# A change to a kernel

A Trainium2 kernel in Tile. Each change is traced through the code before it is run; then its result is given, and at the end why.

## The inputs

From the reference program:

~~~python
D_MODEL = 1024
BATCH = 1
SEQ = 512
DEPTH = 2
HEAD_DIM = 64
GRID_W = 64
Q_BLOCK = 128
EPS = 1e-6
NEG_BIG = -1e30
F_MIN = 1e-6
A_HEADS = 6
A_KV_HEADS = 2
ROPE_THETA = 10000.0
B_HEADS = 4
B_KEY_DIM = 64
B_CHUNK = 64
C_HEADS = 6
C_KV_HEADS = 2
C_BRANCHES = ((128, 1), (512, 4), (2048, 16))
D_FF = 2816
CONV_W = 3
A_W = A_HEADS * HEAD_DIM
B_W = B_HEADS * HEAD_DIM
B_K = B_HEADS * B_KEY_DIM
C_W = C_HEADS * HEAD_DIM
MIX_W = A_W + B_W + C_W
SPLITS = (A_W, A_KV_HEADS * HEAD_DIM, A_KV_HEADS * HEAD_DIM,
          B_K, B_K, B_K, B_W, B_W,
          C_W, C_KV_HEADS * HEAD_DIM, C_KV_HEADS * HEAD_DIM)
IN_W = sum(SPLITS)
kernel_name = "hybrid_parallel_rope_hgrn2_dilated_encoder"
_drawn_inputs = setup_inputs
def setup_inputs(seed: int = 0) -> dict:
    key = jax.random.key(seed)
    ks = jax.random.split(key, 20)
    nrm = lambda k, shape, s: jax.random.normal(k, shape, jnp.float32) * s
    return {
        "x": nrm(ks[0], (BATCH, SEQ, D_MODEL), 1.0),
        "c": nrm(ks[1], (BATCH, D_MODEL), 1.0),
        "w_ada": nrm(ks[2], (DEPTH, D_MODEL, 6 * D_MODEL), D_MODEL ** -0.5),
        "b_ada": nrm(ks[3], (DEPTH, 6 * D_MODEL), 0.01),
        "norm_g": 1.0 + nrm(ks[4], (DEPTH, 2, D_MODEL), 0.01),
        "w_in": nrm(ks[5], (DEPTH, D_MODEL, IN_W), D_MODEL ** -0.5),
        "a_q_norm": 1.0 + nrm(ks[6], (DEPTH, HEAD_DIM), 0.01),
        "a_k_norm": 1.0 + nrm(ks[7], (DEPTH, HEAD_DIM), 0.01),
        "b_lb": nrm(ks[8], (2, DEPTH, B_K), 0.5),
        "b_out_norm": 1.0 + nrm(ks[9], (DEPTH, HEAD_DIM), 0.01),
        "c_q_norm": 1.0 + nrm(ks[10], (DEPTH, HEAD_DIM), 0.01),
        "c_k_norm": 1.0 + nrm(ks[11], (DEPTH, HEAD_DIM), 0.01),
        "w_out": nrm(ks[12], (DEPTH, MIX_W, D_MODEL), MIX_W ** -0.5),
        "w_up": nrm(ks[13], (DEPTH, D_MODEL, 2 * D_FF), D_MODEL ** -0.5),
        "conv_w": nrm(ks[14], (DEPTH, CONV_W, 2 * D_FF), CONV_W ** -0.5),
        "conv_b": nrm(ks[15], (DEPTH, 2 * D_FF), 0.01),
        "w_down": nrm(ks[16], (DEPTH, D_FF, D_MODEL), D_FF ** -0.5),
    }
def setup_inputs(seed=0):
    import zlib
    import numpy as np
    out = dict(_drawn_inputs(seed))
    spreads = {}
    factors = {'norm_g': 4.774,
     'a_q_norm': 8.0,
     'a_k_norm': 8.0,
     'b_out_norm': 8.0,
     'c_q_norm': 8.0,
     'c_k_norm': 8.0,
     'conv_b': 7.222}
    for name, (base, spread) in spreads.items():
        noise = np.random.default_rng([zlib.crc32(name.encode()), seed]).standard_normal(out[name].shape)
        drawn = base * np.exp(spread * noise) if base else spread * noise
        out[name] = __import__('jax').numpy.asarray(drawn.astype(out[name].dtype))
    for name, factor in factors.items():
        out[name] = (out[name] * factor).astype(out[name].dtype)
    return out
~~~

## The kernel

This version passes the check below. Parts that the changes do not touch are left out, as marked.

~~~python
from contextlib import ExitStack
import numpy as np
import concourse.bass as bass
import concourse.tile as tile
from concourse import mybir
from concourse.masks import make_identity
from concourse._compat import with_exitstack
F32 = mybir.dt.float32
F32R = mybir.dt.float32r
BF16 = mybir.dt.bfloat16
U8 = mybir.dt.uint8
AF = mybir.ActivationFunctionType
ALU = mybir.AluOpType
AX = mybir.AxisListType
PSUM = bass.MemoryType.PSUM
P = 128
L = 2
D = 1024
KT = 8
S = 512
TT = 4
HD = 64
EPS = 1e-6
F_MIN = 1e-6
BIG = 1e30
DFF = 2816
NFF = DFF // P
LEVELS = (128, 64, 32, 16)
BASE = 8
def _cols(a):
    a = a.reshape(a.shape[:-1] + (-1, P))
    return np.moveaxis(a, -1, 0)
def _fm(w, cols):
    k = w.shape[0] // P
    out = np.stack([w[:, c] for c in cols])
    return out.reshape(len(cols), k, P, P).transpose(0, 2, 1, 3).reshape(len(cols), P, k * P)
def _tm(w, cols):
    out = np.stack([w[:, c] for c in cols])
    nb = len(cols)
    return out.reshape(nb, 4, 2, P, 512).transpose(0, 1, 3, 2, 4).reshape(nb, 4, P, 1024)
def _consts():
    half = HD // 2
# ... lines 43 to 55 left out
    mult = (d <= 64).astype(np.int64) + ((d <= 256) & (d % 4 == 0)) + ((d <= 1024) & (d % 16 == 0))
# ... lines 57 to 61 left out
    same = s // BASE == tk // BASE
# ... lines 63 to 72 left out
def _arrange(i):
# ... lines 74 to 97 left out
    o["gains"] = np.stack([np.stack([np.concatenate([np.tile(f[a][l], 6), np.tile(f[b][l], 2)])
                                     for a, b in (("a_q_norm", "a_k_norm"), ("c_q_norm", "c_k_norm"))]) for l in range(L)])
    o["lb"] = f["b_lb"].reshape(2, L, 4, 64).transpose(0, 3, 1, 2).reshape(P, L, 4)
    o["gout"] = np.tile(f["b_out_norm"].T, (2, 1))
    o.update(_consts())
    return {k: np.ascontiguousarray(v) for k, v in o.items()}
def interleave(procs, seq=None, log=None):
    live = {n: [0.0, g, sp] for n, (g, sp) in procs.items()}
    seq = iter(seq or "")
    while live:
        want = next(seq, None)
        names = sorted(live, key=lambda n: (n != want, live[n][0]))
        for n in names:
            e = live[n]
            try:
                c = next(e[1])
            except StopIteration:
                del live[n]
                break
            if c is not None:
                if log is not None:
                    log.append(n)
                e[0] += c / e[2]
                break
        else:
            raise RuntimeError("every process waits")
LOG = [[], []]
K = dict(
    speed=[(1.0, 1.0, 1.0, 0.3), (1.0, 1.0, 1.0, 0.3)],
    order=["a v c f0 q0 f1 g0 f2 q1 f3 g1", "a v c f0 q0 f1 g0 f2 q1 f3 g1"],
    seq=[None, None],
    tq0=["mm mm sc sc"] * 2, tv=["hg hg tp tp"] * 2, tq1=["mm mm hg hg"] * 2,
    side0=[1, 1, 1, 1, 1, 1, 1, 1], lside=3,
    wpri=1000, wpri0=1, xq=(), raw=3, ada=2, pb=4, hd=3, he=4, nx=0,
)
@with_exitstack
def trunk(ctx: ExitStack, tc: tile.TileContext, a, out):
    nc = tc.nc
    V, A, G, T = nc.vector, nc.scalar, nc.gpsimd, nc.tensor
    cp = ctx.enter_context(tc.tile_pool(name="cp", bufs=1))
    wp = ctx.enter_context(tc.tile_pool(name="wp", bufs=2))
    hp = ctx.enter_context(tc.tile_pool(name="hp", bufs=1))
    ps = ctx.enter_context(tc.tile_pool(name="ps", bufs=1, space=PSUM))
    def psum(tag):
        return ps.tile([P, 512], F32, tag=tag, bufs=2, name="ps_" + tag)
    def const(name, shape, src, eng=nc.scalar):
        t = cp.tile(shape, F32, name=name)
        eng.dma_start(out=t, in_=src)
        return t
    csb = const("csb", [P, D], a["c"].broadcast_to([P, D]))
    xs = []
    for k in range(KT):
        t = hp.tile([P, S], F32, tag="x", bufs=8, name="x")
        (nc.scalar if k in K["xq"] else nc.sync).dma_start(out=t, in_=a["x"][k])
        xs.append(t)
    b_ada = const("b_ada", [P, L, 48], a["b_ada"], nc.sync)
    norm_g = const("norm_g", [P, L, 2, KT], a["norm_g"], nc.sync)
    last_silu = A.activation(out=csb, in_=csb, func=AF.Silu)
    ones = cp.tile([P, P], F32, name="ones")
    G.memset(ones, 1.0)
    epsc = cp.tile([P, 1], F32, name="epsc")
    G.memset(epsc, EPS)
    wpri = [K["wpri0"]]
    def wload(src, n):
        with tc.high_priority(offset=wpri[0]):
            return wload_(src, n)
    def wload_(src, n):
        raw = wp.tile([P, 1024], F32, tag="raw", bufs=K["raw"], name="raw")
        nc.sync.dma_start(out=raw[:, :n], in_=src)
        hi = wp.tile([P, 1024], F32R, tag="whi", bufs=2, name="whi")
        A.copy(out=hi[:, :n], in_=raw[:, :n])
        lo = wp.tile([P, 1024], F32R, tag="wlo", bufs=2, name="wlo")
        V.tensor_tensor(out=lo[:, :n], in0=raw[:, :n], in1=hi[:, :n].bitcast(F32), op=ALU.subtract)
        return hi, lo
    def dense_fm(acc, src, rhs, k0=0, n=None):
        have = len(rhs)
        n = n or have
        for k0 in range(k0, have, 8):
            nk = min(8, have - k0)
            hi, lo = wload(src[:, k0 * P:(k0 + nk) * P], nk * P)
            for k in range(nk):
                sl = slice(k * P, (k + 1) * P)
                rh, rl = rhs[k0 + k]
                first, last = k0 + k == 0, k0 + k == n - 1
                T.matmul(acc, hi[:, sl], rh, start=first, stop=False)
                T.matmul(acc, hi[:, sl], rl, start=False, stop=False)
                T.matmul(acc, lo[:, sl], rh, start=False, stop=last)
            yield 0.65 * nk
    def dense_tm(accs, src, lhs):
        for c in range(4):
            hi, lo = wload(src[c], 1024)
            for k in range(2):
                kt = 2 * c + k
                lh, ll = lhs[kt]
                wh, wl = hi[:, k * 512:(k + 1) * 512], lo[:, k * 512:(k + 1) * 512]
                for t in range(TT):
                    sl = slice(t * P, (t + 1) * P)
                    T.matmul(accs[t], lh[:, sl], wh, start=kt == 0, stop=False)
                    T.matmul(accs[t], ll[:, sl], wh, start=False, stop=False)
                    T.matmul(accs[t], lh[:, sl], wl, start=False, stop=kt == KT - 1)
            yield 5.2
    def split(x, hi, lo):
        A.copy(out=hi, in_=x)
        V.tensor_tensor(out=lo, in0=x, in1=hi.bitcast(F32), op=ALU.subtract)
    modc = [cp.tile([P, 48], F32, name=f"modc{l}") for l in range(L)]
    def ada(l, j, side=False, w=None, after=None):
        if w is None:
            w = wp.tile([P, D], F32, tag="ada", bufs=K["ada"], name="adaw")
        nc.sync.dma_start(out=w, in_=a["w_ada"][l, j])
        col = modc[l][:, j:j + 1]
        if side:
            G.tensor_tensor(out=w, in0=w, in1=csb, op=ALU.mult)
            with tc.issue_after(after.ins) if after else ExitStack():
                A.activation(out=w, in_=w, func=AF.Copy, accum_out=col)
            G.tensor_tensor(out=col, in0=col, in1=b_ada[:, l, j:j + 1], op=ALU.add)
        else:
            V.tensor_tensor_reduce(out=w, in0=w, in1=csb, scale=1.0, scalar=b_ada[:, l, j:j + 1], op0=ALU.mult, op1=ALU.add,
                                   accum_out=col)
    def hpair():
        hi = hp.tile([P, S], F32R, tag="h", bufs=16, name="h_hi")
        lo = hp.tile([P, S], F32R, tag="h", bufs=16, name="h_lo")
        return hi, lo
    def inv_rms(dst, src, n):
        A.activation(out=dst, in_=src, func=AF.Ln, scale=1.0 / n, bias=epsc[:, 0:1])
        return A.activation(out=dst, in_=dst, func=AF.Exp, scale=-0.5)
    class Norm:
        def __init__(self, new, l, which, both=False):
            self.new, self.l, self.w, self.n, self.both = new, l, which, 0, both
            self.ga = cp.tile([P, KT], F32, tag="ga", name="ga")
            self.acc = None
        def total(self, sq, start, stop):
            if self.acc is None:
                self.acc = psum("tp")
            T.matmul(self.acc, ones, sq, start=start, stop=stop)
        def square(self, x):
            sq = self.new("sq", 3)
            if self.n % 2 and self.both:
                V.tensor_tensor(out=sq, in0=x, in1=x, op=ALU.mult)
            else:
                A.activation(out=sq, in_=x, func=AF.Square)
            if self.n == 0:
                self.ssq = sq
            elif self.n < KT - 1:
                V.tensor_tensor(out=sq, in0=self.ssq, in1=sq, op=ALU.add)
                self.ssq = sq
            else:
                self.total(self.ssq, True, False)
                self.total(sq, False, True)
            self.n += 1
        def rms(self, after=None):
            self.rb = self.new("rb", 1)
            if after is None:
                inv_rms(self.rb, self.acc, D)
                return
            with tc.issue_after(after.ins):
                pre = A.preload_act_table_set("natural_log_exp_and_others")
            with tc.issue_after(pre.ins):
                return inv_rms(self.rb, self.acc, D)
        def gains(self, k0, k1):
            sc = modc[self.l][:, 24 * self.w + 8:24 * self.w + 16]
            V.scalar_tensor_tensor(out=self.ga[:, k0:k1], in0=sc[:, k0:k1], scalar=1.0, in1=norm_g[:, self.l, self.w, k0:k1],
                                   op0=ALU.add, op1=ALU.mult)
        def scaled(self, k, z, x):
            G.tensor_scalar(out=z, in0=x, scalar1=self.ga[:, k:k + 1], scalar2=1.0, op0=ALU.mult, op1=ALU.mult)
        def finish(self, k, z):
            sh = modc[self.l][:, 24 * self.w + k:24 * self.w + k + 1]
            hi, lo = hpair()
            self.last = A.activation(out=hi, in_=z, func=AF.Identity, bias=sh)
            V.scalar_tensor_tensor(out=lo, in0=z, scalar=sh, in1=hi.bitcast(F32), op0=ALU.add, op1=ALU.subtract)
            return hi, lo
    def late(name, shape, dt=F32):
        return cp.tile(shape, dt, name=name)
    conv = late("conv", [P, L, NFF, 2, 4])
    rope = late("rope", [P, 2, TT, HD])
    blk = late("blk", [P, P])
    role = late("role", [P, 2])
# ... lines 274 to 277 left out
    rst = late("rst", [P, S], BF16)
    masks = late("masks", [P, 6, TT, P], U8)
    lbe, lb, lbc, sm = (late(n, [P, L, 4]) for n in ("lbe", "lb", "lbc", "sm"))
    lbm, lbs, cum = (late(n, [P, 4]) for n in ("lbm", "lbs", "cum"))
    def constants(mf, rf, after):
        mf = mf[:, 0:6 * P].rearrange("p (n s) -> p n s", s=P)
        with tc.issue_after(after.ins):
# ... lines 285 to 287 left out
        V.tensor_copy(out=rst, in_=rf)
        V.tensor_copy(out=masks, in_=mf.unsqueeze(2).broadcast_to([P, 6, TT, P]))
        V.tensor_tensor(out=lbm, in0=lbr[:, 0], in1=lbr[:, 1], op=ALU.max)
        for l in range(L):
            V.tensor_tensor(out=lbe[:, l], in0=lbr[:, l], in1=lbm, op=ALU.subtract)
        A.activation(out=lbe, in_=lbe, func=AF.Exp)
        V.tensor_tensor(out=lbs, in0=lbe[:, 0], in1=lbe[:, 1], op=ALU.add)
        V.reciprocal(out=lbs, in_=lbs)
        V.tensor_tensor(out=sm, in0=lbe, in1=lbs.unsqueeze(1).broadcast_to([P, L, 4]), op=ALU.mult)
        V.tensor_copy(out=cum, in_=sm[:, 0])
        V.tensor_tensor(out=lb[:, 0], in0=cum, in1=sm[:, 0], op=ALU.subtract)
# ... lines 299 to 301 left out
        V.tensor_scalar(out=lbc, in0=lb, scalar1=-1.0, scalar2=1.0, op0=ALU.mult, op1=ALU.add)
    hs = []
    for l in range(L):
        xd = a["x"] if l == 0 else xdram
        with tc.tile_pool(name=f"mix{l}", bufs=1) as mp:
            vst = mp.tile([P, TT, 4, 2, HD], F32R, name="vst")
            bi = mp.tile([P, TT, 4, HD], F32, name="bi")
            sgs, fs, qs, done = {}, {}, {}, set()
            os_ = []
            def w(tag, bufs=1, dt=F32, n=512):
                return mp.tile([P, n], dt, tag=tag, bufs=bufs, name=tag)
            def need(*keys):
                while not all(k in done for k in keys):
                    yield None
            def sigmoid(dst, src):
                A.activation(out=dst, in_=src, func=AF.Exp, scale=-1.0)
                A.activation(out=dst, in_=dst, func=AF.Ln, bias=1.0)
                A.activation(out=dst, in_=dst, func=AF.Exp, scale=-1.0)
            tags = dict(sq=("p", K["pb"]), rb=("hqq", 1))
            nm_ = Norm(lambda tag, bufs: w(*tags[tag]), 0, 0, both=True) if l == 0 else None
            def first():
                nm = nm_
                for k in range(KT):
                    nm.square(xs[k])
                rms = nm.rms(last_silu)
                os_.extend(hp.tile([P, S], F32, tag="x", bufs=8, name="o") for _ in range(KT))
                room = []
                for k in range(2 * KT):
                    r = k % 6
                    room.append(None if r < 2 else mp.tile([P, D], F32, tag=("pth", "ptl")[r % 2], bufs=2, name="adaw"))
                for k in range(KT):
                    ada(0, 8 + k, w=room[2 * k])
                    ada(0, k, side=K["side0"][k], w=room[2 * k + 1], after=rms)
                    nm.gains(k, k + 1)
                    z = w("hE", K["he"])
                    V.scalar_tensor_tensor(out=z, in0=xs[k], scalar=nm.ga[:, k:k + 1], in1=nm.rb, op0=ALU.mult, op1=ALU.mult)
                    hs.append(nm.finish(k, z))
                    yield
            def proj_f(h):
                acc = psum("mm")
                yield from dense_fm(acc, a["w_inf"][l, h], hs)
                f = w("hf", 2)
                sigmoid(f, acc)
                V.tensor_scalar(out=f, in0=f, scalar1=lbc[:, l, h:h + 1], scalar2=lb[:, l, h:h + 1], op0=ALU.mult, op1=ALU.add)
                V.tensor_scalar(out=f, in0=f, scalar1=F_MIN, scalar2=None, op0=ALU.max)
                fs[h] = f
                done.add(f"f{h}")
            def proj_q(i):
                acc = psum("mm")
                yield from dense_fm(acc, a["w_inf"][l, 4 + i], hs)
                for j in range(2):
                    q = w("hq", 2)
                    A.copy(out=q[0:64], in_=acc[64 * j:64 * j + 64])
                    A.copy(out=q[64:128], in_=acc[64 * j:64 * j + 64])
                    qs[2 * i + j] = q
                done.add(f"q{i}")
            def proj_g(i):
                acc = psum("mm")
                yield from dense_fm(acc, a["w_inf"][l, 6 + i], hs)
                sg = w("sg", 2)
                sigmoid(sg, acc)
                V.scalar_tensor_tensor(out=sg, in0=sg, scalar=gout[:, l:l + 1], in1=acc, op0=ALU.mult, op1=ALU.mult)
                sgs[i] = sg
                done.add(f"g{i}")
            def proj_v():
                accs = [psum(g) for g in K['tv'][l].split()]
                yield from dense_tm(accs, a["w_int"][l, 0], hs)
                for t in range(TT):
                    src = accs[t][:, 0:256].rearrange("p (h d) -> p h d", d=HD)
                    A.copy(out=vst[:, t, :, 0, :], in_=src)
                    V.tensor_tensor(out=vst[:, t, :, 1, :], in0=src, in1=vst[:, t, :, 0, :].bitcast(F32), op=ALU.subtract)
                    A.copy(out=bi[:, t], in_=accs[t][:, 256:512].rearrange("p (h d) -> p h d", d=HD))
                done.add("v")
            def proj_qk(m, xgs):
                accs = [psum(g) for g in (K['tq0'], K['tq1'])[m][l].split()]
                yield from dense_tm(accs, a["w_int"][l, 1 + m], hs)
                gq = w("gq")
                nc.scalar.dma_start(out=gq, in_=a["gains"][l, m:m + 1, :].broadcast_to([P, 512]))
                G.tensor_scalar(out=gq[:, 0:384], in0=gq[:, 0:384], scalar1=(0.125, -0.125)[m], scalar2=1.0,
                                op0=ALU.mult, op1=ALU.mult)
                v3 = lambda z: z.rearrange("p (h d) -> p h d", d=HD)
                v5 = lambda z: z.rearrange("p (h g s d) -> p h g s d", g=2, s=2, d=16)
                sss, mine = [], []
                for t in range(TT):
                    acc = accs[t]
                    xg = os_[5 * m + t] if t < 3 else w("qxg")
                    V.tensor_tensor(out=xg, in0=acc, in1=gq, op=ALU.mult)
                    sq = w("p", K['pb'])
                    A.activation(out=sq, in_=acc, func=AF.Square)
                    ss = mp.tile([P, 8], F32, tag="qss", bufs=4, name="qss")
                    V.tensor_reduce(out=ss, in_=v3(sq), axis=AX.X, op=ALU.add)
                    sss.append(ss)
                    mine.append(xg)
                    yield 0.5
                for t in range(TT):
                    ss, xg = sss[t], mine[t]
                    rs = mp.tile([P, 3, 8], F32, tag="qrs", bufs=2, name="qrs")
                    r_, v_, u_ = rs[:, 0], rs[:, 1], rs[:, 2]
                    inv_rms(r_, ss, HD)
                    V.tensor_scalar(out=v_, in0=ss, scalar1=1.0 / HD, scalar2=EPS, op0=ALU.mult, op1=ALU.add)
                    V.tensor_tensor(out=u_, in0=r_, in1=r_, op=ALU.mult)
                    V.tensor_tensor(out=u_, in0=u_, in1=v_, op=ALU.mult)
                    V.tensor_scalar(out=u_, in0=u_, scalar1=-0.5, scalar2=1.5, op0=ALU.mult, op1=ALU.add)
                    V.tensor_tensor(out=r_, in0=r_, in1=u_, op=ALU.mult)
                    if m == 0:
                        t1 = w("p", K['pb'])
                        t2 = w("p", K['pb'])
                        G.tensor_tensor(out=v3(t1), in0=v3(xg), in1=rope[:, 0, t].unsqueeze(1).broadcast_to([P, 8, HD]), op=ALU.mult)
                        sn = rope[:, 1, t].rearrange("p (g s d) -> p g s d", s=2, d=16)
                        for g in range(2):
                            G.tensor_tensor(out=v5(t2)[:, :, g], in0=v5(xg)[:, :, g, ::-1, :],
                                            in1=sn[:, g].unsqueeze(1).broadcast_to([P, 8, 2, 16]), op=ALU.mult)
                        V.tensor_tensor(out=xg, in0=t1, in1=t2, op=ALU.add)
                    V.tensor_tensor(out=v3(xg), in0=v3(xg), in1=r_.unsqueeze(2).broadcast_to([P, 8, HD]), op=ALU.mult)
                    xgs.append(xg)
                    yield 0.5
                done.add(f"qk{m}")
            def stack(g, xgs, stacks):
                grp = mp.tile([P, 5, S], F32R, tag="qkT", bufs=2, name="qkT")
                stacks[g] = grp
                for t in range(TT):
                    xg = xgs[t]
                    qv = xg[:, 192 * g:192 * g + 192].rearrange("p (h d) -> p h d", d=HD)
                    kv = xg[:, 384 + 64 * g:448 + 64 * g]
                    kb = kv.unsqueeze(1).broadcast_to([P, 2, HD])
                    st = mp.tile([P, 5, 2, HD], F32R, tag="qkst", bufs=2, name="qkst")
                    A.copy(out=st[:, 0:3, 0], in_=qv)
                    V.tensor_tensor(out=st[:, 0:3, 1], in0=qv, in1=st[:, 0:3, 0].bitcast(F32), op=ALU.subtract)
                    A.copy(out=st[:, 3], in_=kb)
                    V.tensor_tensor(out=st[:, 4], in0=kb, in1=st[:, 3].bitcast(F32), op=ALU.subtract)
                    sl = slice(t * P, (t + 1) * P)
                    fl = lambda n: st[:, n].rearrange("p c d -> p (c d)").bitcast(F32)
                    tp = psum("tp")
                    for n in range(4):
                        T.transpose(tp[:, n * P:(n + 1) * P], fl(n), ident)
                    A.copy(out=grp[:, 0:4, sl], in_=tp.rearrange("p (n q) -> p n q", q=P))
                    tp = psum("tp")
                    T.transpose(tp[:, 0:P], fl(4), ident)
                    A.copy(out=grp[:, 4, sl], in_=tp[:, 0:P])
                    yield 1.5
            def attend(m, h, stacks):
# ... lines 443 to 448 left out
                for t in range(TT):
                    sl = slice(t * P, (t + 1) * P)
                    if t % 2 == 0:
                        pth = mp.tile([P, TT, 2 * P], F32R, tag="pth", bufs=2, name="pth")
                        ptl = mp.tile([P, TT, 2 * P], F32R, tag="ptl", bufs=2, name="ptl")
# ... lines 454 to 456 left out
                    mx = mp.tile([P, 4], F32, tag="mx", bufs=4, name="mx")
# ... lines 458 to 483 left out
                tmp = mp.tile([64, S], F32, tag="p", bufs=K['pb'], name="avt")
# ... lines 485 to 488 left out
            def hgrn(h):
# ... lines 490 to 550 left out
                dc = mp.tile([P, 4], F32, tag="hdc", bufs=1, name="hdc")
# ... lines 552 to 568 left out
                st = mp.tile([P, TT, HD], F32, tag="hst", bufs=1, name="hst")
# ... lines 570 to 589 left out
            def hgrn_out(i):
                o = os_[3 + i]
                sq = w("hE", K['he'])
                A.activation(out=sq, in_=o, func=AF.Square)
                acc = psum("hg")
                T.matmul(acc, blk, sq, start=True, stop=True)
                inv_rms(sq, acc, HD)
                V.tensor_tensor(out=sq, in0=sq, in1=sgs[i], op=ALU.mult)
                V.tensor_tensor(out=o, in0=o, in1=sq, op=ALU.mult)
                yield 3.0
            def b_side():
                for i in range(2):
                    yield from need(f"q{i}")
                    for j in range(2):
                        yield from need(f"f{2 * i + j}")
                        yield from hgrn(2 * i + j)
                    yield from need(f"g{i}")
                    yield from hgrn_out(i)
                done.add("b")
            xgA, xgC, stA, stC = [], [], {}, {}
            def a_side():
                yield from need("qk0")
                yield from stack(0, xgA, stA)
                yield from stack(1, xgA, stA)
                yield from need("v")
                for h in range(3):
                    yield from attend(0, h, stA)
                yield from need("qk1")
                yield from stack(0, xgC, stC)
                for h in range(3, 6):
                    yield from attend(0, h, stA)
                done.add("a")
                yield from stack(1, xgC, stC)
                for h in range(6):
                    yield from attend(1, h, stC)
            ms, waccs = [], []
            def dense():
                jobs = dict(f0=proj_f(0), f1=proj_f(1), f2=proj_f(2), f3=proj_f(3), q0=proj_q(0), q1=proj_q(1), g0=proj_g(0),
                            g1=proj_g(1), v=proj_v(), a=proj_qk(0, xgA), c=proj_qk(1, xgC))
                order = K['order'][l].split()
                if l == 0:
                    nf = first()
                    head = [jobs[n] for n in order[:2]]
                    for c in range(4):
                        next(nf)
                        next(nf)
                        if c == 1:
                            constants(w("tab", 2, n=896), w("hkT"), nm_.last)
                        for g in head:
                            yield next(g)
                    wpri[0] = K["wpri"]
                for n in order:
                    g = jobs[n]
                    yield from g
                yield from need("a", "b")
                for k in range(5):
                    ms.append(hpair())
                    split(os_[k], *ms[k])
                for f in range(4):
                    acc = psum(("mm", "hg")[f // 2])
                    waccs.append(acc)
                    yield from dense_fm(acc, a["w_out"][l, f], ms, n=8)
            def late_ada():
                if l == 0:
                    yield from need("v")
                    for n, j in enumerate(list(range(16, 24)) + list(range(32, 40)) + list(range(24, 32))):
                        ada(0, j, side=K["lside"] and n % K["lside"] == 1)
                        yield 1.2
            if l > 0:
                os_.extend(hp.tile([P, S], F32, tag="x", bufs=8, name="o") for _ in range(KT))
            sp = K["speed"][l]
            interleave(dict(d=(dense(), sp[0]), b=(b_side(), sp[1]), a=(a_side(), sp[2]), m=(late_ada(), sp[3])), K["seq"][l], LOG[l])
            for k in range(5, KT):
                ms.append(hpair())
                split(os_[k], *ms[k])
        with tc.tile_pool(name=f"nrmb{l}", bufs=1) as np_:
            new = lambda tag, bufs: np_.tile([P, S], F32, tag=tag, bufs=bufs, name=tag)
            nm = Norm(new, l, 1)
            nm.gains(0, KT)
            xs, zs = [], []
            for k in range(KT):
                t = hp.tile([P, S], F32, tag="x", bufs=8, name="x")
                nc.scalar.dma_start(out=t, in_=xd[k])
                if k < 4:
                    acc = waccs[k]
                    for _ in dense_fm(acc, a["w_out"][l, k], ms, k0=5, n=8):
                        pass
                else:
                    acc = psum(("mm", "sc")[k // 2 % 2])
                    for _ in dense_fm(acc, a["w_out"][l, k], ms):
                        pass
                V.scalar_tensor_tensor(out=t, in0=acc, scalar=modc[l][:, 16 + k:17 + k], in1=t, op0=ALU.mult, op1=ALU.add)
                xs.append(t)
                nm.square(t)
                zs.append(new("xg", KT))
                nm.scaled(k, zs[k], t)
            nm.rms()
            hs = []
            for k in range(KT):
                V.tensor_tensor(out=zs[k], in0=zs[k], in1=nm.rb, op=ALU.mult)
                hs.append(nm.finish(k, zs[k]))
        adas = []
        if l == 0:
            adas += [(0, j) for j in range(40, 48)]
        if l + 1 < L:
            adas += [(l + 1, j) for j in list(range(8, 16)) + list(range(8)) + list(range(16, 48))]
        total, traced = len(adas), 0
        with tc.tile_pool(name=f"ffn{l}", bufs=1) as fp:
            acts = []
            def conv_u(acc, i, j):
                wv = lambda n: conv[:, l, i, j, n:n + 1]
                u = fp.tile([P, S], F32, tag=f"u{j}", bufs=2, name="u")
                A.activation(out=u, in_=acc, func=AF.Identity, scale=wv(1), bias=wv(3))
                V.scalar_tensor_tensor(out=u[:, 1:S], in0=acc[:, 0:S - 1], scalar=wv(0), in1=u[:, 1:S], op0=ALU.mult, op1=ALU.add)
                V.scalar_tensor_tensor(out=u[:, 0:S - 1], in0=acc[:, 1:S], scalar=wv(2), in1=u[:, 0:S - 1], op0=ALU.mult, op1=ALU.add)
                return u
            for i in range(NFF):
                us = []
                for j in range(2):
                    acc = psum(("mm", "sc")[i % 2])
                    for _ in dense_fm(acc, a["w_up"][l, 2 * i + j], hs):
                        pass
                    us.append(conv_u(acc, i, j))
                last_silu = A.activation(out=us[0], in_=us[0], func=AF.Silu)
                G.tensor_tensor(out=us[0], in0=us[0], in1=us[1], op=ALU.mult)
                hi = fp.tile([P, S], F32R, tag="ahi", bufs=NFF, name="ahi")
                lo = fp.tile([P, S], F32R, tag="alo", bufs=NFF, name="alo")
                split(us[0], hi, lo)
                acts.append((hi, lo))
                while adas and total - len(adas) < total * (i + 1) * 2 / (3 * NFF):
                    ada(*adas.pop(0))
            with tc.tile_pool(name=f"nrma{l}", bufs=1) as np_:
                if l + 1 < L:
                    xdram = nc.dram_tensor(f"xd{l}", (KT, P, S), F32, kind="Internal").ap()
                    new = lambda tag, bufs: np_.tile([P, S], F32, tag=tag, bufs=bufs, name=tag)
                    nm = Norm(new, l + 1, 0)
                    hs, zs = [], []
                for k in range(KT):
                    acc = psum("mm")
                    for _ in dense_fm(acc, a["w_down"][l, k], acts):
                        if adas:
                            ada(*adas.pop(0))
                    V.scalar_tensor_tensor(out=xs[k], in0=acc, scalar=modc[l][:, 40 + k:41 + k], in1=xs[k], op0=ALU.mult, op1=ALU.add)
                    if l == L - 1:
                        nc.scalar.dma_start(out=out[k], in_=xs[k])
                    else:
                        nc.scalar.dma_start(out=xdram[k], in_=xs[k])
                        nm.square(xs[k])
                        if not k:
                            nm.gains(0, KT)
                        zs.append(hp.tile([P, S], F32, tag="h", bufs=16, name="xg"))
                        nm.scaled(k, zs[k], xs[k])
                while adas:
                    ada(*adas.pop(0))
                if l + 1 < L:
                    nm.rms(last_silu)
                    for k in range(KT):
                        z = new("z", 2)
                        V.tensor_tensor(out=z, in0=zs[k], in1=nm.rb, op=ALU.mult)
                        hs.append(nm.finish(k, z))
def build(nc, arrays):
    args = {}
    for name, v in arrays.items():
        args[name] = nc.dram_tensor(f"in_{name}", v.shape, mybir.dt.from_np(v.dtype), kind="ExternalInput").ap()
    out = nc.dram_tensor("out_0", (KT, P, S), F32, kind="ExternalOutput").ap()
    with tile.TileContext(nc) as tc:
        trunk(tc, args, out)
def kernel(**inputs):
    import concourse.bacc as bacc
    from concourse.bass_utils import run_bass_kernel_spmd as run
    nc = bacc.Bacc("TRN2", target_bir_lowering=False, num_devices=1)
    arrays = _arrange(inputs)
    build(nc, arrays)
    r = run(nc, [{f"in_{k}": v for k, v in arrays.items()}], core_ids=[0])
    y = np.asarray(r.results[0]["out_0"])
    return np.ascontiguousarray(y.transpose(2, 0, 1).reshape(1, S, D))
~~~

## The check

Each version is built for the chip and then run in the instruction-level simulator with its race detector on. The run must end, and the outputs must be finite and agree with the reference within bounds. A version can fail by a data race, a semaphore race, a deadlock, NaN or inf, wrong values, a read of memory that it has not written, or a refusal by the build. The simulator fills memory that was never written with NaN and refuses most reads of bytes that still belong to an earlier tile. Tile gives a tile its slot at its first write; tiles of one tag take their slots in the order in which the code first writes them, while other ready work may be reordered; a deadlock over slots is found when the kernel is built. The race detector takes semaphore waits and drains, with what follows from them, as order. Queue order serves between TensorE's matmuls and transposes, except in the row-tile case below; on another engine it does not order a compute instruction's write after an earlier compute instruction's read, whatever the distance. It also counts as data races, when nothing orders them, two engines on one PSUM bank and 32-partition quadrant, reads included; two matmuls from different row tiles of one tiling mode into one bank and quadrant; and two Pool instructions in which different Q7 cores both read or both write the same 16 partitions, the cores being counted from each operand's start partition. A wait on an engine's compute instruction covers its earlier compute instructions. Most reads of SBUF or PSUM bytes last written under another tensor's name are refused, padding included.

## Change 1, to the kernel above

~~~diff
--- before.py
+++ after.py
@@ -27,6 +27,7 @@
 NFF = DFF // P
 LEVELS = (128, 64, 32, 16)
 BASE = 8
+ALL, HALVES = slice(0, S), (slice(0, S // 2), slice(S // 2, S))
 def _cols(a):
     a = a.reshape(a.shape[:-1] + (-1, P))
     return np.moveaxis(a, -1, 0)
@@ -128,7 +129,7 @@
     seq=[None, None],
     tq0=["mm mm sc sc"] * 2, tv=["hg hg tp tp"] * 2, tq1=["mm mm hg hg"] * 2,
     side0=[1, 1, 1, 1, 1, 1, 1, 1], lside=3,
-    wpri=1000, wpri0=1, xq=(), raw=3, ada=2, pb=4, hd=3, he=4, nx=0,
+    wpri=1000, wpri0=1, xq=(), raw=3, ada=2, pb=4, hd=3, he=4, wo=["05 15 25 35"] * 2, wob="mm mm hg hg mm mm sc sc".split(),
 )
 @with_exitstack
 def trunk(ctx: ExitStack, tc: tile.TileContext, a, out):
@@ -158,12 +159,15 @@
     epsc = cp.tile([P, 1], F32, name="epsc")
     G.memset(epsc, EPS)
     wpri = [K["wpri0"]]
+    def wraw(src, n):
+        raw = wp.tile([P, 1024], F32, tag="raw", bufs=K["raw"], name="raw")
+        nc.sync.dma_start(out=raw[:, :n], in_=src)
+        return raw
     def wload(src, n):
         with tc.high_priority(offset=wpri[0]):
             return wload_(src, n)
     def wload_(src, n):
-        raw = wp.tile([P, 1024], F32, tag="raw", bufs=K["raw"], name="raw")
-        nc.sync.dma_start(out=raw[:, :n], in_=src)
+        raw = wraw(src, n)
         hi = wp.tile([P, 1024], F32R, tag="whi", bufs=2, name="whi")
         A.copy(out=hi[:, :n], in_=raw[:, :n])
         lo = wp.tile([P, 1024], F32R, tag="wlo", bufs=2, name="wlo")
@@ -183,18 +187,35 @@
                 T.matmul(acc, hi[:, sl], rl, start=False, stop=False)
                 T.matmul(acc, lo[:, sl], rh, start=False, stop=last)
             yield 0.65 * nk
-    def dense_tm(accs, src, lhs):
-        for c in range(4):
-            hi, lo = wload(src[c], 1024)
+    def dense_half(acc, hi, lo, rhs, k0, n, sl):
+        for k in range(hi.shape[-1] // P):
+            rh, rl = (t[:, sl] for t in rhs[k0 + k])
+            wsl = slice(k * P, (k + 1) * P)
+            T.matmul(acc[:, sl], hi[:, wsl], rh, start=k0 + k == 0, stop=False)
+            T.matmul(acc[:, sl], hi[:, wsl], rl, start=False, stop=False)
+            T.matmul(acc[:, sl], lo[:, wsl], rh, start=False, stop=k0 + k == n - 1)
+    def dense_tm(accs, src, lhs, halves=False):
+        def go(c, hi, lo, ts):
             for k in range(2):
                 kt = 2 * c + k
                 lh, ll = lhs[kt]
                 wh, wl = hi[:, k * 512:(k + 1) * 512], lo[:, k * 512:(k + 1) * 512]
-                for t in range(TT):
+                for t in ts:
                     sl = slice(t * P, (t + 1) * P)
                     T.matmul(accs[t], lh[:, sl], wh, start=kt == 0, stop=False)
                     T.matmul(accs[t], ll[:, sl], wh, start=False, stop=False)
                     T.matmul(accs[t], lh[:, sl], wl, start=False, stop=kt == KT - 1)
+        c0 = 0
+        if halves:
+            ws = [wload(src[c], 1024) for c in range(2)]
+            for ts in ((0, 1), (2, 3)):
+                for c in range(2):
+                    go(c, *ws[c], ts)
+                    yield 2.6
+            c0 = 2
+        for c in range(c0, 4):
+            hi, lo = wload(src[c], 1024)
+            go(c, hi, lo, range(TT))
             yield 5.2
     def split(x, hi, lo):
         A.copy(out=hi, in_=x)
@@ -222,49 +243,46 @@
         return A.activation(out=dst, in_=dst, func=AF.Exp, scale=-0.5)
     class Norm:
         def __init__(self, new, l, which, both=False):
-            self.new, self.l, self.w, self.n, self.both = new, l, which, 0, both
+            self.new, self.l, self.w, self.both = new, l, which, both
             self.ga = cp.tile([P, KT], F32, tag="ga", name="ga")
-            self.acc = None
-        def total(self, sq, start, stop):
+            self.acc, self.rb, self.sq = None, None, []
+        def total(self, sq, sl, start, stop):
             if self.acc is None:
                 self.acc = psum("tp")
-            T.matmul(self.acc, ones, sq, start=start, stop=stop)
-        def square(self, x):
-            sq = self.new("sq", 3)
-            if self.n % 2 and self.both:
-                V.tensor_tensor(out=sq, in0=x, in1=x, op=ALU.mult)
+            T.matmul(self.acc[:, sl], ones, sq[:, sl], start=start, stop=stop)
+        def square(self, k, x, sl=ALL):
+            if len(self.sq) == k:
+                self.sq.append(self.new("sq", 3))
+            sq = self.sq[k]
+            if k % 2 and self.both:
+                V.tensor_tensor(out=sq[:, sl], in0=x[:, sl], in1=x[:, sl], op=ALU.mult)
             else:
-                A.activation(out=sq, in_=x, func=AF.Square)
-            if self.n == 0:
-                self.ssq = sq
-            elif self.n < KT - 1:
-                V.tensor_tensor(out=sq, in0=self.ssq, in1=sq, op=ALU.add)
-                self.ssq = sq
-            else:
-                self.total(self.ssq, True, False)
-                self.total(sq, False, True)
-            self.n += 1
-        def rms(self, after=None):
-            self.rb = self.new("rb", 1)
-            if after is None:
-                inv_rms(self.rb, self.acc, D)
-                return
-            with tc.issue_after(after.ins):
-                pre = A.preload_act_table_set("natural_log_exp_and_others")
-            with tc.issue_after(pre.ins):
-                return inv_rms(self.rb, self.acc, D)
+                A.activation(out=sq[:, sl], in_=x[:, sl], func=AF.Square)
+            if 0 < k < KT - 1:
+                V.tensor_tensor(out=sq[:, sl], in0=self.sq[k - 1][:, sl], in1=sq[:, sl], op=ALU.add)
+            elif k == KT - 1:
+                self.total(self.sq[k - 1], sl, True, False)
+                self.total(sq, sl, False, True)
+        def rms(self, after=None, sl=ALL):
+            if self.rb is None:
+                self.rb = self.new("rb", 1)
+            with ExitStack() as es:
+                if after is not None:
+                    with tc.issue_after(after.ins):
+                        pre = A.preload_act_table_set("natural_log_exp_and_others")
+                    es.enter_context(tc.issue_after(pre.ins))
+                return inv_rms(self.rb[:, sl], self.acc[:, sl], D)
         def gains(self, k0, k1):
             sc = modc[self.l][:, 24 * self.w + 8:24 * self.w + 16]
             V.scalar_tensor_tensor(out=self.ga[:, k0:k1], in0=sc[:, k0:k1], scalar=1.0, in1=norm_g[:, self.l, self.w, k0:k1],
                                    op0=ALU.add, op1=ALU.mult)
-        def scaled(self, k, z, x):
-            G.tensor_scalar(out=z, in0=x, scalar1=self.ga[:, k:k + 1], scalar2=1.0, op0=ALU.mult, op1=ALU.mult)
-        def finish(self, k, z):
+        def finish(self, k, x, z, pair, sl=ALL):
             sh = modc[self.l][:, 24 * self.w + k:24 * self.w + k + 1]
-            hi, lo = hpair()
+            hi, lo = (t[:, sl] for t in pair)
+            z = z[:, sl]
+            V.scalar_tensor_tensor(out=z, in0=x[:, sl], scalar=self.ga[:, k:k + 1], in1=self.rb[:, sl], op0=ALU.mult, op1=ALU.mult)
             self.last = A.activation(out=hi, in_=z, func=AF.Identity, bias=sh)
             V.scalar_tensor_tensor(out=lo, in0=z, scalar=sh, in1=hi.bitcast(F32), op0=ALU.add, op1=ALU.subtract)
-            return hi, lo
     def late(name, shape, dt=F32):
         return cp.tile(shape, dt, name=name)
     conv = late("conv", [P, L, NFF, 2, 4])
@@ -322,7 +340,7 @@
             def first():
                 nm = nm_
                 for k in range(KT):
-                    nm.square(xs[k])
+                    nm.square(k, xs[k])
                 rms = nm.rms(last_silu)
                 os_.extend(hp.tile([P, S], F32, tag="x", bufs=8, name="o") for _ in range(KT))
                 room = []
@@ -334,8 +352,8 @@
                     ada(0, k, side=K["side0"][k], w=room[2 * k + 1], after=rms)
                     nm.gains(k, k + 1)
                     z = w("hE", K["he"])
-                    V.scalar_tensor_tensor(out=z, in0=xs[k], scalar=nm.ga[:, k:k + 1], in1=nm.rb, op0=ALU.mult, op1=ALU.mult)
-                    hs.append(nm.finish(k, z))
+                    hs.append(hpair())
+                    nm.finish(k, xs[k], z, hs[k])
                     yield
             def proj_f(h):
                 acc = psum("mm")
@@ -374,7 +392,7 @@
                 done.add("v")
             def proj_qk(m, xgs):
                 accs = [psum(g) for g in (K['tq0'], K['tq1'])[m][l].split()]
-                yield from dense_tm(accs, a["w_int"][l, 1 + m], hs)
+                yield from dense_tm(accs, a["w_int"][l, 1 + m], hs, l > 0 and m == 0)
                 gq = w("gq")
                 nc.scalar.dma_start(out=gq, in_=a["gains"][l, m:m + 1, :].broadcast_to([P, 512]))
                 G.tensor_scalar(out=gq[:, 0:384], in0=gq[:, 0:384], scalar1=(0.125, -0.125)[m], scalar2=1.0,
@@ -622,7 +640,15 @@
                 yield from stack(1, xgC, stC)
                 for h in range(6):
                     yield from attend(1, h, stC)
-            ms, waccs = [], []
+                    if h % 2:
+                        done.add(f"o{5 + h // 2}")
+            ms, waccs = [], {}
+            room = [(t, n) for t, n in (("hE", K["he"]), ("hd", K["hd"]), ("hb", 1), ("hat", 1), ("hkT", 1), ("hqq", 1), ("hf", 2),
+                                        ("hq", 2), ("sg", 2), ("gq", 1)) for _ in range(n)]
+            def mixed(n):
+                while len(ms) < n:
+                    ms.append([w(*room.pop(0), F32R) for _ in range(2)])
+                    split(os_[len(ms) - 1], *ms[-1])
             def dense():
                 jobs = dict(f0=proj_f(0), f1=proj_f(1), f2=proj_f(2), f3=proj_f(3), q0=proj_q(0), q1=proj_q(1), g0=proj_g(0),
                             g1=proj_g(1), v=proj_v(), a=proj_qk(0, xgA), c=proj_qk(1, xgC))
@@ -642,13 +668,16 @@
                     g = jobs[n]
                     yield from g
                 yield from need("a", "b")
-                for k in range(5):
-                    ms.append(hpair())
-                    split(os_[k], *ms[k])
-                for f in range(4):
-                    acc = psum(("mm", "hg")[f // 2])
-                    waccs.append(acc)
-                    yield from dense_fm(acc, a["w_out"][l, f], ms, n=8)
+                for e in K["wo"][l].split():
+                    f, n = int(e[0]), int(e[1])
+                    if n > 5:
+                        yield from need(f"o{n - 1}")
+                    mixed(n)
+                    acc, k0 = waccs.get(f, (None, 0))
+                    if acc is None:
+                        acc = psum(K["wob"][f])
+                    yield from dense_fm(acc, a["w_out"][l, f], ms[:n], k0=k0, n=KT)
+                    waccs[f] = acc, n
             def late_ada():
                 if l == 0:
                     yield from need("v")
@@ -659,35 +688,35 @@
                 os_.extend(hp.tile([P, S], F32, tag="x", bufs=8, name="o") for _ in range(KT))
             sp = K["speed"][l]
             interleave(dict(d=(dense(), sp[0]), b=(b_side(), sp[1]), a=(a_side(), sp[2]), m=(late_ada(), sp[3])), K["seq"][l], LOG[l])
-            for k in range(5, KT):
-                ms.append(hpair())
-                split(os_[k], *ms[k])
-        with tc.tile_pool(name=f"nrmb{l}", bufs=1) as np_:
-            new = lambda tag, bufs: np_.tile([P, S], F32, tag=tag, bufs=bufs, name=tag)
+            mixed(KT)
+            new = lambda tag, _: w("p", K["pb"])
             nm = Norm(new, l, 1)
             nm.gains(0, KT)
-            xs, zs = [], []
+            xs = []
             for k in range(KT):
                 t = hp.tile([P, S], F32, tag="x", bufs=8, name="x")
                 nc.scalar.dma_start(out=t, in_=xd[k])
-                if k < 4:
-                    acc = waccs[k]
-                    for _ in dense_fm(acc, a["w_out"][l, k], ms, k0=5, n=8):
-                        pass
-                else:
-                    acc = psum(("mm", "sc")[k // 2 % 2])
-                    for _ in dense_fm(acc, a["w_out"][l, k], ms):
-                        pass
-                V.scalar_tensor_tensor(out=t, in0=acc, scalar=modc[l][:, 16 + k:17 + k], in1=t, op0=ALU.mult, op1=ALU.add)
                 xs.append(t)
-                nm.square(t)
-                zs.append(new("xg", KT))
-                nm.scaled(k, zs[k], t)
-            nm.rms()
-            hs = []
-            for k in range(KT):
-                V.tensor_tensor(out=zs[k], in0=zs[k], in1=nm.rb, op=ALU.mult)
-                hs.append(nm.finish(k, zs[k]))
+            def residual(k, acc, sl=ALL):
+                t = xs[k]
+                V.scalar_tensor_tensor(out=t[:, sl], in0=acc[:, sl], scalar=modc[l][:, 16 + k:17 + k], in1=t[:, sl], op0=ALU.mult, op1=ALU.add)
+                nm.square(k, t, sl)
+            for k in range(KT - 2):
+                acc, k0 = waccs.get(k, (None, 0))
+                if acc is None:
+                    acc = psum(K["wob"][k])
+                for _ in dense_fm(acc, a["w_out"][l, k], ms, k0=k0, n=KT):
+                    pass
+                residual(k, acc)
+            last = [(k, psum(K["wob"][k]), *wload(a["w_out"][l, k], D)) for k in range(KT - 2, KT)]
+            hs = [hpair() for _ in range(KT)]
+            for sl in HALVES:
+                for k, acc, hi, lo in last:
+                    dense_half(acc, hi, lo, ms, 0, KT, sl)
+                    residual(k, acc, sl)
+                nm.rms(None, sl)
+                for k in range(KT):
+                    nm.finish(k, xs[k], w("tab", 2, n=896), hs[k], sl)
         adas = []
         if l == 0:
             adas += [(0, j) for j in range(40, 48)]
@@ -704,12 +733,18 @@
                 V.scalar_tensor_tensor(out=u[:, 0:S - 1], in0=acc[:, 1:S], scalar=wv(2), in1=u[:, 0:S - 1], op0=ALU.mult, op1=ALU.add)
                 return u
             for i in range(NFF):
+                accs = [psum(("mm", "sc")[i % 2]) for _ in range(2)]
+                if i == 0:
+                    ws = [wload(a["w_up"][l, j], D) for j in range(2)]
+                    for sl in HALVES:
+                        for j in range(2):
+                            dense_half(accs[j], *ws[j], hs, 0, KT, sl)
                 us = []
                 for j in range(2):
-                    acc = psum(("mm", "sc")[i % 2])
-                    for _ in dense_fm(acc, a["w_up"][l, 2 * i + j], hs):
-                        pass
-                    us.append(conv_u(acc, i, j))
+                    if i:
+                        for _ in dense_fm(accs[j], a["w_up"][l, 2 * i + j], hs):
+                            pass
+                    us.append(conv_u(accs[j], i, j))
                 last_silu = A.activation(out=us[0], in_=us[0], func=AF.Silu)
                 G.tensor_tensor(out=us[0], in0=us[0], in1=us[1], op=ALU.mult)
                 hi = fp.tile([P, S], F32R, tag="ahi", bufs=NFF, name="ahi")
@@ -723,30 +758,43 @@
                     xdram = nc.dram_tensor(f"xd{l}", (KT, P, S), F32, kind="Internal").ap()
                     new = lambda tag, bufs: np_.tile([P, S], F32, tag=tag, bufs=bufs, name=tag)
                     nm = Norm(new, l + 1, 0)
-                    hs, zs = [], []
-                for k in range(KT):
+                    hs = []
+                def residual(k, acc, sl=ALL):
+                    V.scalar_tensor_tensor(out=xs[k][:, sl], in0=acc[:, sl], scalar=modc[l][:, 40 + k:41 + k], in1=xs[k][:, sl],
+                                           op0=ALU.mult, op1=ALU.add)
+                    if l + 1 < L:
+                        nm.square(k, xs[k], sl)
+                for k in range(KT if l == L - 1 else KT - 1):
                     acc = psum("mm")
                     for _ in dense_fm(acc, a["w_down"][l, k], acts):
                         if adas:
                             ada(*adas.pop(0))
-                    V.scalar_tensor_tensor(out=xs[k], in0=acc, scalar=modc[l][:, 40 + k:41 + k], in1=xs[k], op0=ALU.mult, op1=ALU.add)
-                    if l == L - 1:
-                        nc.scalar.dma_start(out=out[k], in_=xs[k])
-                    else:
-                        nc.scalar.dma_start(out=xdram[k], in_=xs[k])
-                        nm.square(xs[k])
-                        if not k:
-                            nm.gains(0, KT)
-                        zs.append(hp.tile([P, S], F32, tag="h", bufs=16, name="xg"))
-                        nm.scaled(k, zs[k], xs[k])
+                    if k == 0 and l + 1 < L:
+                        nm.gains(0, KT)
+                    residual(k, acc)
+                    nc.scalar.dma_start(out=(out if l == L - 1 else xdram)[k], in_=xs[k])
                 while adas:
                     ada(*adas.pop(0))
                 if l + 1 < L:
-                    nm.rms(last_silu)
-                    for k in range(KT):
-                        z = new("z", 2)
-                        V.tensor_tensor(out=z, in0=zs[k], in1=nm.rb, op=ALU.mult)
-                        hs.append(nm.finish(k, z))
+                    k = KT - 1
+                    src = a["w_down"][l, k]
+                    ws = [(8 * c, *wload(src[:, c * D:(c + 1) * D], D)) for c in range(2)]
+                    with tc.high_priority(offset=wpri[0]):
+                        raw = wraw(src[:, 2 * D:DFF], DFF - 2 * D)
+                        for c, n in ((16, 4), (20, 2)):
+                            hi, lo = (fp.tile([P, S], F32R, tag=f"u{j}", bufs=2, name="wu")[:, 0:n * P] for j in range(2))
+                            split(raw[:, (c - 16) * P:(c - 16 + n) * P], hi, lo)
+                            ws.append((c, hi, lo))
+                    acc = psum("mm")
+                    hs = [hpair() for _ in range(KT)]
+                    for n, sl in enumerate(HALVES):
+                        for c, hi, lo in ws:
+                            dense_half(acc, hi, lo, acts, c, NFF, sl)
+                        residual(k, acc, sl)
+                        nm.rms(None if n else last_silu, sl)
+                        for i in range(KT):
+                            nm.finish(i, xs[i], new("z", 2), hs[i], sl)
+                    nc.scalar.dma_start(out=xdram[k], in_=xs[k])
 def build(nc, arrays):
     args = {}
     for name, v in arrays.items():
~~~

### Trace

1. Hunks in order.
- `HALVES` gives columns 0:256 and 256:512.
- K gains `wo` and `wob` (PSUM tags for w_out).
- `wraw` is split out of `wload_`.
- `dense_half` is new; `dense_tm` can run tiles (0,1) then (2,3) on two preloaded chunks (`whi`, `wlo`, 2 slots).
- `Norm` works per slice and keeps the list `self.sq`; `scaled` moves into `finish`.
- `first` and `proj_qk` are adapted.
- `ms` moves from tag `h` to borrowed mix-pool tags (`room`).
- Norm 2 moves into the mix pool: `sq` and `rb` both on tag `p` (4 slots), z on `tab`; k=6,7 run by halves.
- w_up i=0 runs by halves.
- Layer 0 w_down k=7 runs by halves, with weights on `whi`/`wlo` and `u0`/`u1`.

2. PSUM groups by halves. Does the second `start=True` spoil an open group? The Trainium skill, "PSUM — Partial Sum Buffer", states that a first matmul clears the written-bits of the whole bank but not the data, and that matmuls complete in order.
- `dense_half` runs k=0..7 on 0:256, from `start=k0 + k == 0` to `stop=k0 + k == n - 1`, before 256:512 starts. `last` holds two live `sc` tiles, so two banks.
- In w_up i=0, half 0 of both accs finishes first. Its data survive the clear, and `conv_u` reads after both halves.
- In w_down k=7, c = 0, 8, 16, 20 with 8, 8, 4, 2 blocks covers 0..21. Start falls only at 0 and stop at 21 = NFF-1.
- `nm.acc` gets a start/stop pair per half.
- VectorE reads `acc[:, 0:256]` while half 1 may be written in the same bank. Tile serializes two engines on one bank within one tile, so this is ordered.

3. `dense_tm` halves (l=1, m=0). The order is c0 and c1 on t=0,1, then c0 and c1 on t=2,3. Each `accs[t]` sees kt=0 first with start. Two loads fit 2 slots, and chunk 2 waits for the readers of chunk 0, which need nothing later.

4. `room` holds 4+3+1+1+1+1+2+2+2+1 = 18 entries, and 8 pairs use 16. `mixed(5)` takes hE×4, hd×3, hb, hat, hkT after `need("a", "b")`. `mixed(KT)` takes hqq, hf×2, hq×2, sg. No tag is asked for more than its count. The uses of hd, hb and hat lie in left-out lines of hgrn and are not judged.

5. Tag `x` (8 slots). All eight `xs` loads are now traced after `mixed(KT)`. Each needs an `os_` slot, which is freed by `split(os_[...])`, and that needs only room slots. The w_out indices hold: f=0..3 run k=0..4, then resume with `k0=5` on mm, mm, hg, hg. k=4 takes `mm` once `residual(0)` has read acc0.

6. Tag `p` in norm 2, `new = lambda tag, _: w("p", K["pb"])`, 4 slots. Who is live?
- For k=1..5, sq[k] is written and sq[k-1] is read at full width and then released. After k=5 only sq5 is live.
- Half 0, k=6: sq6 is written, and `in0=self.sq[k - 1][:, sl]` reads sq5[0:256]. sq5 is read again in half 1, so it stays live.
- Half 0, k=7: sq7 is written, and `total` reads sq6 and sq7. Both are reused in half 1.
- `nm.rms(None, sl)` writes `rb`, the fourth tile. Live tiles: sq5, sq6, sq7, rb, which is 4 of 4.

The count fits. Does rb's slot depend on later work? If slots rotate in order, rb (ninth tile) takes the slot of sq4, last read by the add at k=5, and sq7 takes that of sq3. If slots come from a free pool, the same one is free. Half 1 allocates nothing on `p`, because `len(self.sq) == k` fails and `self.rb` exists. No cycle forms here.

Values: in half 1, Square overwrites sq6[256:512], adds sq5[256:512], which holds the full-width sum of k=0..5, and `total` adds sq7. Each half is written before it is read.

7. z on `w("tab", 2, n=896)`, sliced `z[:, sl]` within 0:512. It is written by `scalar_tensor_tensor(out=z` before both reads. There are 16 tiles over 2 slots, and each is released by its `hi` and `lo` instructions.

8. Tag `h` (16 slots), `hs = [hpair() ...]`.
- In norm 2 the old `hs` were last read by the projections, and `ms` no longer lives on `h`. All 16 slots come free before the first `finish`.
- In the FFN tail the old `hs` are last read by w_up i=21, which is earlier code.
- The first-write order is hi0, lo0, hi1 and so on, as coded. Half 1 fills 256:512 before full-width readers. w_up i=0 half 0 reads only 0:256.

9. Weights for `last`: two `wload`s hold both `whi`/`wlo` slots through both halves. They wait for k=4's and k=5's matmuls. The next loads (w_up `ws`) wait for half 1 of k=6,7. Could those waiting high-priority copies block ScalarE? Tile gives the slot at the first write, so the copy is placed only after the release. The two `sc` tiles and the `tp` tiles come free once attend has finished with them.

10. FFN tail, layer 0.
- `sq` has 3 slots. sq6 (full width, read in both halves through `self.total(self.sq[k - 1], ...)`) and sq7 are live, which is 2. `rb` has its own tag and `z` has 2 slots.
- `raw` (3 slots): the third load has 2816-2048 = 768 columns. The splits read 0:512 and 512:768, all written.
- The `u0` and `u1` tags each take two tiles over 2 slots. The earlier `us` of i=20,21 are released after `split(us[0], hi, lo)`. Tile size is 512×4 bytes as before.
- `wsl` uses `hi.shape[-1] // P` = 4 and 2 against `acts[16..21]`.
- All `ada` calls are drained before this block. `nm.gains(0, KT)` reads modc[1][8:16], which are entries 8..15 of the 56 in `adas`, and those are drained by i=21 (limit 37.3). The shifts modc[1][0:8] are entries 16..23.
- `ga` (1 slot): the previous holder is last read in norm 2's `finish`, before the FFN ends.
- `xdram[7]` is stored after both halves. `xs` are read by `finish` before layer 1's `os_` take the `x` slots.

11. Operands. `finish` uses a VectorE `scalar_tensor_tensor` with all SBUF inputs at partition 0, and `residual` has one PSUM input. F32R tiles are written by `A.copy`, `A.activation` and VectorE subtract, and the matmuls read them as F32R under their own names. Space shrinks: the `nrmb` pool is gone, no tag grows, and `xg` is dropped. In `first`, `sq` on `p` is a plain chain. The removed `G.tensor_scalar` carried only waits for its own tiles.

12. Weighing. No fault follows from the printed lines. The tightest place is tag `p` with sq5, sq6, sq7 and rb on exactly 4 slots, closed by `if len(self.sq) == k` and `if self.rb is None`, which stop any fifth tile. The next risk is the second-half start in a shared bank, closed by `stop=k0 + k == n - 1` ending half 0 first. What remains open is the borrowed tags in left-out lines and slot scheduling. The forecast is a pass.

Verdict before the run: it passes the check (chance of passing: 70 in 100).

### Result

The version passed the check.

## Why change 1 passed

A near version deadlocked:

~~~text
DeadlockException: Deadlock detected!
Tile whi_6494 (needed by I-6495, InstTensorCopy from kernel.py::172) is waiting for a slot of tag 'whi' (without tag= or offset=, a tile's tag is its name) of pool 'wp' (bufs=2); all of that tag's slots are held by whi_6434, whi_6440.
Tile h_hi_6189 (needed by I-6293, InstActivation from kernel.py::285) is waiting for a slot of tag 'h' of pool 'hp' (bufs=16); all of that tag's slots are held by h_hi_6181, h_hi_6183, h_hi_6185, h_hi_6187, h_lo_6182, h_lo_6184, h_lo_6186, h_lo_6188, xg_5558, xg_5659, xg_5760, xg_5861, xg_5962, xg_6063, xg_6155, xg_6269.
[cut]
~~~

From that version to this one (the hunks that bear on the fault; 5 others are left out):

~~~diff
--- before.py
+++ after.py
@@ -277,10 +277,9 @@
             V.scalar_tensor_tensor(out=self.ga[:, k0:k1], in0=sc[:, k0:k1], scalar=1.0, in1=norm_g[:, self.l, self.w, k0:k1],
                                    op0=ALU.add, op1=ALU.mult)
-        def scaled(self, k, z, x):
-            G.tensor_scalar(out=z, in0=x, scalar1=self.ga[:, k:k + 1], scalar2=1.0, op0=ALU.mult, op1=ALU.mult)
-        def finish(self, k, z, pair, sl=ALL):
+        def finish(self, k, x, z, pair, sl=ALL):
             sh = modc[self.l][:, 24 * self.w + k:24 * self.w + k + 1]
             hi, lo = (t[:, sl] for t in pair)
             z = z[:, sl]
+            V.scalar_tensor_tensor(out=z, in0=x[:, sl], scalar=self.ga[:, k:k + 1], in1=self.rb[:, sl], op0=ALU.mult, op1=ALU.mult)
             self.last = A.activation(out=hi, in_=z, func=AF.Identity, bias=sh)
             V.scalar_tensor_tensor(out=lo, in0=z, scalar=sh, in1=hi.bitcast(F32), op0=ALU.add, op1=ALU.subtract)
@@ -773,7 +765,4 @@
                     if l + 1 < L:
                         nm.square(k, xs[k], sl)
-                        if len(zs) == k:
-                            zs.append(hp.tile([P, S], F32, tag="h", bufs=16, name="xg"))
-                        nm.scaled(k, zs[k][:, sl], xs[k][:, sl])
                 for k in range(KT if l == L - 1 else KT - 1):
                     acc = psum("mm")
@@ -805,7 +794,5 @@
                         nm.rms(None if n else last_silu, sl)
                         for i in range(KT):
-                            z = new("z", 2)
-                            V.tensor_tensor(out=z[:, sl], in0=zs[i][:, sl], in1=nm.rb[:, sl], op=ALU.mult)
-                            nm.finish(i, z, hs[i], sl)
+                            nm.finish(i, xs[i], new("z", 2), hs[i], sl)
                     nc.scalar.dma_start(out=xdram[k], in_=xs[k])
 def build(nc, arrays):
~~~

The weak point is tag `h` in the layer 0 FFN tail, where the norm now runs by halves. The rule comes from the code: `hs = [hpair() for _ in range(KT)]` takes 8 × 2 = 16 tiles under `bufs=16`. In code order half 0 first writes all 16 before half 1's `finish` calls, and they stay live for the layer 1 projections. Nothing else on `h` may outlive half 0.

The near version kept `zs.append(hp.tile([P, S], F32, tag="h", bufs=16, name="xg"))`. Each `xg` is read again in half 1 by `in0=zs[i][:, sl]`, so 8 + 16 = 24 tiles needed 16 slots. The message matches: `h_hi_6189` waits while four `h_hi`, four `h_lo` and eight `xg` tiles hold the tag. The fifth pair needs an `xg` release, which needs half 1, whose `z` tiles are first written after half 0's. The `whi_6494` wait is likely a consequence. The build finds this cycle, so no program results.

The original kernel also had `xg` on `h`, but each was read once at full width and released just before its pair was written.

The passing version drops `xg`. `finish` reads `xs` directly, `V.scalar_tensor_tensor(out=z, in0=x[:, sl], scalar=self.ga[:, k:k + 1], in1=self.rb[:, sl], ...)`, into a short-lived `new("z", 2)` tile. A chip run of this version: not run.

The trace in hindsight. Step 8 decided it: the previous holders of `h` were gone before the 16 new tiles were written, and step 11 noted that `xg` is dropped. The trace did not link the two, and step 12 ranked tag `p` (sq5, sq6, sq7, rb on 4 slots) as the tightest place, although `h` is equally full at 16 of 16. Step 4 rested on left-out lines for `hd`, `hb` and `hat`, and step 6 did not count the `avt` tile of `attend` on `p`, whose readers are also unprinted. The passing run settles these borrowed tags and the slot scheduling left open in step 12, for the build and the simulator.

To carry over. When a stage is split into column halves, every tile read or written in both halves stays live across the whole loop. Recount each tag's live tiles at the end of the first half against `bufs`, including temporaries that were previously released one by one.
